# A change to a kernel

A Trainium2 kernel in Tile. Each change is traced through the code before it is run; then its result is given, and at the end why.

## The inputs

From the reference program:

~~~python
D_MODEL = 1024
BATCH = 1
SEQ = 1024
DEPTH = 1
CHUNK = 64
SUB = 16
N_SUB = CHUNK // SUB
EPS = 1e-6
A_HEADS = 8
A_DK = 128
A_KEY = A_HEADS * A_DK
A_DV = D_MODEL // A_HEADS
B_HEADS = 4
B_KEY = D_MODEL // 2
B_DK = B_KEY // B_HEADS
B_DV = D_MODEL // B_HEADS
B_RANK = 16
B_GATE_NORM = 16.0
C_HEADS = 8
C_DK = 128
C_KEY = C_HEADS * C_DK
C_DV = D_MODEL // C_HEADS
C_CONV = 4
C_QKV = 2 * C_KEY + D_MODEL
D_FF = 4 * D_MODEL
N_BRANCH = 3
SPLITS = (A_KEY, A_KEY, D_MODEL, D_MODEL,
          B_KEY, B_KEY, D_MODEL, B_RANK, D_MODEL,
          C_QKV, C_HEADS, C_HEADS, D_MODEL,
          N_BRANCH * D_MODEL)
N_IN = 2 * A_KEY + 2 * D_MODEL + 2 * B_KEY + 2 * D_MODEL + B_RANK + C_QKV + 2 * C_HEADS + D_MODEL + N_BRANCH * D_MODEL
_first_inputs = first_inputs
_narrow_inputs = first_inputs
D_MIX = D_MODEL
HEAD_DIM = 64
A_WIDTH = 3 * D_MIX // 8
A_HEADS_2 = A_WIDTH // HEAD_DIM
A_BLOCK = 128
B_WIDTH = 3 * D_MIX // 8
B_HEADS_2 = B_WIDTH // HEAD_DIM
def setup_inputs(seed=0):
    out = dict(first_inputs(seed))
    for name, value in second_inputs(seed + 1).items():
        if name != "x":
            out[name + "_2"] = value
    return out
def setup_inputs(seed=0):
    import zlib
    import numpy as np
    out = dict(_drawn_inputs(seed))
    spreads = {}
    factors = {'norm_mix_g_2': 8.0,
     'a_v_norm_g_2': 8.0,
     'a_spatial_w_2': 2.679,
     'a_spatial_b_2': 8.0,
     'b_conv_b_2': 8.0,
     'b_rg_w_2': 8.0,
     'b_rg_b_2': 64.0,
     'b_ig_w_2': 7.202,
     'b_ig_b_2': 64.0,
     'b_lambda_2': 4.785,
     'c_a_re_2': 64.0,
     'c_a_im_2': 39.048,
     'c_log_dt_2': 6.667,
     'c_b_re_2': 58.112,
     'c_b_im_2': 59.992,
     'c_c_re_2': 57.696,
     'c_c_im_2': 60.248,
     'c_glu_w_2': 7.092,
     'c_glu_b_2': 8.0,
     'mix_out_norm_g_2': 8.0,
     'norm_ffn_g_2': 8.0,
     'router_group_w_2': 4.708,
     'router_group_b_2': 8.0,
     'router_expert_w_2': 5.799,
     'router_expert_b_2': 64.0,
     'expert_w_gate_2': 4.708,
     'expert_w_up_2': 4.353,
     'expert_w_down_2': 4.366,
     'final_norm_g_2': 8.364}
    for name, (base, spread) in spreads.items():
        noise = np.random.default_rng([zlib.crc32(name.encode()), seed]).standard_normal(out[name].shape)
        drawn = base * np.exp(spread * noise) if base else spread * noise
        out[name] = jnp.asarray(drawn.astype(out[name].dtype))
    for name, factor in factors.items():
        out[name] = (out[name] * factor).astype(out[name].dtype)
    return out
~~~

## The kernel

This version passes the check below. Parts that the changes do not touch are left out, as marked.

~~~python
import math
from contextlib import ExitStack
import concourse.bass as bass
import concourse.tile as tile
from concourse import mybir
from concourse._compat import with_exitstack
import concourse._compat as _compat
def _quiet(msg, *args, **kwargs):
    pass
_compat.warn_once_per_call_stack = _quiet
_compat.log.warn_once_per_call_stack = _quiet
F32 = mybir.dt.float32
F32R = mybir.dt.float32r
I32 = mybir.dt.int32
U32 = mybir.dt.uint32
AF = mybir.ActivationFunctionType
OP = mybir.AluOpType
AX = mybir.AxisListType
# ... lines 19 to 22 left out
T = 1024
D = 1024
NT = 8
EPS = 1e-6
PASSES = ((0, 0), (0, 1), (1, 0))
ORDER = [4 * g + j for j in range(4) for g in range(4)]
def bcast_rows(ap, n, parts=128):
    return bass.AP(tensor=ap.tensor, offset=ap.offset, ap=[[0, parts], [1, n]])
class Kern:
    PRI, PRC = 4000, 8000
    AHEAD = 6
# ... lines 34 to 40 stand in the diff
        s.ctx, s.tc, s.nc, s.A, s.out, s.dbg = ctx, tc, tc.nc, A, out, dbg or {}
        s.clk = 0.0
        s.cst = ctx.enter_context(tc.tile_pool(name="cst", bufs=1))
        s.dr = ctx.enter_context(tc.tile_pool(name="dr", bufs=1, space=DRAM))
        s.pp = ctx.enter_context(tc.tile_pool(name="pp", bufs=1, space=PSUM))
    def emit(s, name, ap, view=None):
        if name in s.dbg:
            d = s.dbg[name]
# ... lines 49 to 63 left out
        return s.pp.tile([128, 512], F32, name="pl", tag="pl", bufs=2)
# ... lines 65 to 68 left out
    def consts(s):
        nc, cst = s.nc, s.cst
        with s.pool("cw") as w:
            fi = w.tile([128, 128], I32, name="fi")
            nc.gpsimd.iota(fi, pattern=[[1, 128]], base=0, channel_multiplier=0)
            pi = w.tile([128, 128], I32, name="pi")
            nc.gpsimd.iota(pi, pattern=[[0, 128]], base=0, channel_multiplier=1)
            xo = w.tile([128, 128], I32, name="xo")
# ... lines 77 to 79 left out
            df = w.tile([128, 128], I32, name="df")
# ... lines 81 to 109 left out
    def split(s, dst, src, n):
        s.nc.scalar.copy(dst[:, 0], src)
        s.nc.vector.tensor_sub(dst[:, 1], src, dst[:, 0].bitcast(F32))
    def piece(s, parts, k, at=None):
# ... lines 114 to 119 left out
        if at is None:
            at = s.wp, "wh", 3
        if isinstance(at, tuple):
            wp, tag, bufs = at
            w = wp.tile([128, 2, 512], F32R, name="wh", tag=tag, bufs=bufs)
        else:
            w = at
# ... lines 127 to 132 left out
    def wcols(s, ap, *ranges, at=(None,) * 4):
        v = ap.rearrange("(k p) n -> p k n", p=128)
        return [s.piece([v[:, 2 * kp:2 * kp + 2, a:a + n] for a, n in ranges], 2, at[kp])
# ... lines 136 to 139 left out
    def g_dense_ch(s, hT, W, evac, ths=(0, 1), ns=(0, 1)):
        acc = {}
        for kp in range(4):
            for n in ns:
                for th in ths:
# ... lines 145 to 147 left out
                    for k in range(2):
                        for i, (a, b) in enumerate(PASSES):
# ... lines 150 to 157 left out
    def g_dense_tok(s, hT, W, evac, tps=range(4)):
        acc = {}
        for kp in range(4):
            for tp in tps:
# ... lines 162 to 164 left out
                for j in range(2):
                    t = 2 * tp + j
                    for k in range(2):
                        for i, (a, b) in enumerate(PASSES):
# ... lines 169 to 188 left out
    def drive(s, blocks, queues):
        cur, state = None, [None] * len(queues)
        while True:
            best, moved = None, False
            for n, q in enumerate(queues):
                if state[n] is None:
# ... lines 195 to 198 left out
                if st[2] is not None:
# ... lines 200 to 202 left out
                if st[1] > s.clk:
                    best = st[1] if best is None else min(best, st[1])
                    continue
                w = next(st[0], False)
                if w is False:
# ... lines 208 to 214 left out
            if cur is None:
                for i, (ok, fn) in enumerate(blocks[:s.AHEAD]):
                    if ok is None or ok():
# ... lines 218 to 220 left out
            if cur is not None:
                if next(cur, False) is False:
                    cur = None
            elif best is not None:
# ... lines 225 to 228 left out
    def to_T(s, src, dst, t4):
        nc = s.nc
        for g in range(2):
            pt = s.psl()
            for k in range(4):
                nc.tensor.transpose(pt[:, k * 128:(k + 1) * 128],
                                    src[:, (4 * g + k) * 128:(4 * g + k + 1) * 128], s.ident)
            pv = pt.rearrange("p (k t) -> p k t", k=4)
            hi = dst[:, 0, 4 * g:4 * g + 4, t4 * 128:(t4 + 1) * 128]
            nc.scalar.copy(hi, pv)
            nc.vector.tensor_sub(dst[:, 1, 4 * g:4 * g + 4, t4 * 128:(t4 + 1) * 128], pv,
                                 hi.bitcast(F32))
    def phase0(s, hT):
        nc, A = s.nc, s.A
        g = s.wk.tile([128, D], F32, name="gain0", tag="Gc", bufs=1)
        nc.scalar.dma_start(g, bcast_rows(A["ln_mix_pre"], D))
        x = A["x"][0].rearrange("(t p) d -> t p d", p=128)
        def norm(t):
            xt = (s.wc, s.wk)[t % 2].tile([128, D], F32, name="xt", tag=("wc", "ia")[t % 2], bufs=3)
            nc.sync.dma_start(xt, x[t])
            h = s.wc.tile([128, D], F32, name="h0", tag="ic", bufs=4)
            r = s.wk.tile([128, 1], F32, name="r0", tag="css", bufs=3)
            nc.scalar.activation(h, xt, AF.Square, accum_out=r)
            s.rsqrt(r, r, 1.0 / D, EPS, 1)
# ... lines 253 to 255 left out
        for t in range(NT):
            nxt = norm(t + 1) if t < NT - 1 else None
            s.to_T(h, hT[t // 4], t % 4)
            h = nxt
# ... lines 260 to 263 left out
    def phase1(s):
# ... lines 265 to 267 left out
        yT_d = s.dr.tile([D, T], F32, name="yT_d")
# ... lines 269 to 283 left out
    def units(s, hT, w_in, yT_d):
# ... lines 285 to 289 left out
        on = s.on
        def ready(tag, n):
            return lambda: free[tag] >= n
        def flush(j):
            if {("A", 2 * j), ("A", 2 * j + 1), ("B", j), ("C", 2 * j), ("C", 2 * j + 1)} <= flag:
                QF.append(s.flush_y(j, yT_d))
# ... lines 296 to 306 left out
        def first():
# ... lines 308 to 310 left out
            W1 = s.wcols(w_in, (O["c_q"], 128), (O["c_k"], 128),
                         at=(V0[:, 0], V0[:, 1], (s.wk, "wa", 2), (s.wk, "wa", 2)))
            W2 = s.wcols(w_in, (O["a_q"], 128), (O["a_f"], 128), at=(None, None, None, (s.wk, "G", 2)))
# ... lines 314 to 322 left out
            QC.append(s.small1(hT, w_in, QB))
            yield from s.g_dense_ch(hT, W1, ev1, ths=(1,))
            P["q"], P["k"] = outs
            QC.append(s.chain_c(P, flush))
            yield from s.g_dense_ch(hT, W2, ev2, ths=(1,))
            QA.append(s.gla(qkf, ("A", 0), 0, 0, 128, 0, 0.5, True, flush))
        blocks.append((None, first))
        for j in range(4):
            for hh in range(2):
                h = 2 * j + hh
                P = dict(h=h, j=j, hh=hh) if h else P0
                def cqk(P=P, h=h):
# ... lines 335 to 339 left out
                    QC.append(s.chain_c(P, flush))
# ... lines 341 to 347 left out
                def aqf(h=h, j=j, hh=hh):
# ... lines 349 to 352 left out
                    QA.append(s.gla(qkf, ("A", h), j, hh * 128, 128, hh * 128, 0.5, True, flush))
# ... lines 354 to 357 left out
                if h:
                    blocks.append((ready("ic", 2), cqk))
                blocks.append((ready("ic", 1), cv))
                if hh == 0:
                    blocks.append((ready("V", 1), v))
                if h:
                    blocks.append((ready("ia", 3), aqf))
# ... lines 365 to 367 left out
            def bqk(j=j):
                free["ia"] -= 3
                qkf = yield from s.branch_b(hT, w_in, j)
                QA.append(s.gla(qkf, ("B", j), j, 0, 256, 0, 128.0 ** -0.5, False, flush))
            blocks.append((lambda: free["ia"] >= 3 and "fB" in flag, bqk))
            for e in range(2):
                blocks.append(gate(("GB", j, e), "G", O["b_g"] + j * 256 + e * 128,
                                   O["m"] + 1024 + j * 256 + e * 128,
                                   on["gla_onorm"][:, e * 128:(e + 1) * 128]))
            blocks.append((ready("V", 1), lambda v=v, j=j: v(j, O["b_v"], "VB")))
# ... lines 378 to 407 left out
        s.on = {}
# ... lines 409 to 412 left out
    def small1(s, hT, w_in, QB):
# ... lines 414 to 422 left out
        sm = s.wk.tile([32, T], F32, name="sm", tag="G", bufs=2)
        for th in range(2):
            ps = s.psl()
            for k in range(8):
                for i, (a, b) in enumerate(PASSES):
# ... lines 428 to 481 left out
        rw = s.wc.tile([64, 256], F32, name="rw", tag="oc", bufs=1)
# ... lines 483 to 485 left out
        QB.append(s.decay_b())
        yield 4.0
    def decay_b(s):
# ... lines 489 to 491 left out
        s.fB = s.dr.tile([4, 128, T], F32, name="fB")
        yield s.W_F0
        for h in range(4):
            f = s.wc.tile([128, T], F32, name="fb", tag="raw", bufs=s.B_RAW)
            fs = [f[:, th * 512:(th + 1) * 512] for th in range(2)]
            mn = []
            for th in range(2):
# ... lines 499 to 501 left out
                mn.append(wk.tile([128, 512], F32, name="gmn", tag="tmp2", bufs=2))
# ... lines 503 to 527 left out
    def finish(s, y, po, cs, dv, G, gc, rho, osc, first):
# ... lines 529 to 533 left out
        nc.vector.tensor_reduce(ss[:, :n], sq[:, :n * dv].rearrange("p (c d) -> p c d", c=n),
                                axis=AX.X, op=OP.add)
        r = wk.tile([128, 4], F32, name="orr", bufs=3)
        if rho is not None:
# ... lines 538 to 540 left out
        if rho is not None:
# ... lines 542 to 546 left out
        for i, c in enumerate(cs):
# ... lines 548 to 552 left out
        if not first:
            yv = y[:, cs[0]:cs[0] + n, gc:gc + dv]
            nc.gpsimd.tensor_add(yv, yv, tmp[:, :n * dv].rearrange("p (c d) -> p c d", c=n))
    def gla(s, qkf, key, j, vc, dv, gc, osc, first, flush):
# ... lines 557 to 582 left out
        while h <= 64:
# ... lines 584 to 613 left out
            nb = T // (2 * h)
# ... lines 615 to 643 left out
        V = s.V
        S = None
        n = 512 // dv
        last = key == ("B", 3)
        for c in range(8):
            if c % n == 0:
                po = s.pst() if last and c // n % 2 else s.pss()
            o = po[:, (c % n) * dv:(c % n + 1) * dv]
            v = V[:, c, vc:vc + dv]
            if c < 7:
# ... lines 654 to 656 left out
                if S is None:
# ... lines 658 to 661 left out
            s.mm(o, AT[:, c], v, stop=(S is None))
            if S is not None:
                s.mm(o, q[:, c * 128:(c + 1) * 128], S, start=False)
            S = S2[:, :dv]
            if c % n == n - 1:
                s.finish(s.yacc[j], po, list(range(c - n + 1, c + 1)), dv, G, gc, None, osc, first)
                yield s.W_S if last else s.W_FI
# ... lines 669 to 678 left out
        V = wk.tile([128, 8, 256], F32, name="V", tag="V", bufs=1)
# ... lines 680 to 682 left out
    def branch_a(s, h):
        nc, wk = s.nc, s.wk
        q = wk.tile([128, T], F32, name="aq", tag="ia", bufs=3)
        k = wk.tile([128, T], F32, name="ak", tag="ia", bufs=3)
        f = wk.tile([128, T], F32, name="af", tag="ia", bufs=3)
# ... lines 688 to 699 left out
    def branch_b(s, hT, w_in, j):
        nc, wk, O = s.nc, s.wk, s.OFF
        W = s.wcols(w_in, (O["b_q"] + j * 128, 128), (O["b_k"] + j * 128, 128))
        q = wk.tile([128, T], F32, name="bq", tag="ia", bufs=3)
        k = wk.tile([128, T], F32, name="bk", tag="ia", bufs=3)
        f = wk.tile([128, T], F32, name="bf", tag="ia", bufs=3)
# ... lines 706 to 710 left out
    def flush_y(s, j, yT_d):
# ... lines 712 to 715 left out
        for n in range(2):
            for g in range(2):
# ... lines 718 to 720 left out
                if j == 3:
                    if n == 0:
                        s.yT.append(s.htile("yT"))
                    hi = s.yT[g][:, 0, 6 + n]
                    nc.scalar.copy(hi, pt)
                    nc.vector.tensor_sub(s.yT[g][:, 1, 6 + n], pt, hi.bitcast(F32))
# ... lines 727 to 734 left out
    def conv_silu(s, R, ci, role):
        nc, wk = s.nc, s.wk
        acc = s.wc.tile([128, T], F32, name=f"cv_{role}", tag="ic", bufs=4)
        nc.scalar.activation(acc, R, AF.Copy, scale=s.cw[:, 3, ci:ci + 1])
        for i in range(1, 4):
            nc.vector.scalar_tensor_tensor(acc[:, i:], R[:, :T - i], s.cw[:, 3 - i, ci:ci + 1],
# ... lines 741 to 747 left out
    def conv_block(s, cis):
# ... lines 749 to 751 left out
        def ev(n, th, ps):
            if th == 0:
                R[n] = s.wc.tile([128, T], F32, name="raw", tag="raw", bufs=s.B_RAW)
            nc.scalar.copy(R[n][:, th * 512:(th + 1) * 512], ps)
            if th == 1:
                outs.append(s.conv_silu(R[n], cis[n], n))
        return outs, ev
    def tok_ss(s, src, keep, ss):
        nc, wk = s.nc, s.wk
        for g in range(2):
# ... lines 762 to 768 left out
            nc.vector.tensor_reduce(ss[:, 4 * g:4 * g + 4], sq.rearrange("p (c d) -> p c d", c=4),
                                    axis=AX.X, op=OP.add)
# ... lines 771 to 779 left out
        be = s.wc.tile([128, 8, 128], F32, name="be", tag="be", bufs=1)
# ... lines 781 to 835 left out
    def base_inverse(s):
# ... lines 837 to 840 left out
        X = s.wc.tile([128, 8, 32], F32, name="Xt", bufs=1)
# ... lines 842 to 853 left out
    def inverse(s, P):
# ... lines 855 to 859 left out
        X = s.wc.tile([128, 8, 128], F32, name="X", tag="br", bufs=1)
# ... lines 861 to 895 left out
        lo, up = slice(0, 64), slice(64, 128)
# ... lines 897 to 978 left out
        xt = pool.tile([128, D], F32, name="xr", tag="xr", bufs=2)
# ... lines 980 to 991 left out
    def phase2(s, yT_d, x1_d):
        nc, tc, A = s.nc, s.tc, s.A
        w = A["w_out"][0].rearrange("(k p) n -> p k n", p=128)
        yv = yT_d.rearrange("(k p) t -> p k t", p=128)
        hT = [None, None]
        with s.pool("pw", "right") as pw, s.pool("p2") as pl:
            yT = s.yT
            W = []
            for k in range(8):
# ... lines 1001 to 1003 left out
                for th in range(2 if k < 6 else 0):
                    lo = yT[th][:, 1, k].bitcast(F32)
# ... lines 1006 to 1025 left out
    def phase3(s, hT, x1_d, x2_d):
# ... lines 1027 to 1030 left out
        with s.pool("p3", "right") as pl, s.pool("p3a") as pa:
# ... lines 1032 to 1062 left out
            with s.pool("p3w", "right") as pw:
                at = ((pw, "wu", 8),) * 4
# ... lines 1065 to 1099 left out
    def s5_tables(s, pl):
        nc, A, cst = s.nc, s.A, s.cst
        V = nc.vector
        src = pl.tile([8, 3, 2, 64], F32, name="s5src")
        for i, n in enumerate(("c_a_re_2", "c_a_im_2")):
            nc.scalar.dma_start(src[:, i], A[n][0].rearrange("(g q) p -> q g p", g=2))
        ldt = pl.tile([8, 2], F32, name="ldt")
        nc.scalar.dma_start(ldt, A["c_log_dt_2"][0].rearrange("(g q) -> q g", g=2))
        V.tensor_copy(src[:, 2], ldt[:, :, None].to_broadcast([8, 2, 64]))
        pt = s.pst()
        for i in range(3):
            nc.tensor.transpose(pt[:, i * 8:(i + 1) * 8], src[:, i].rearrange("q g p -> q (g p)"),
# ... lines 1112 to 1114 left out
        are, aim, dt = k[:, 0], k[:, 1], k[:, 2]
# ... lines 1116 to 1119 left out
        V.tensor_scalar(t, th, 0.15915494309189535, None, op0=OP.mult)
        V.tensor_scalar(t, t, 12582912.0, None, op0=OP.add)
        V.tensor_scalar(t, t, 12582912.0, None, op0=OP.subtract)
# ... lines 1123 to 1129 left out
        V.scalar_tensor_tensor(em, t, 1.0, em, op0=OP.add, op1=OP.mult)
# ... lines 1131 to 1136 left out
        V.scalar_tensor_tensor(re1, c1, 1.0, em, op0=OP.add, op1=OP.mult)
        V.tensor_add(re1, re1, c1)
        V.scalar_tensor_tensor(im1, em, 1.0, sn, op0=OP.add, op1=OP.mult)
# ... lines 1140 to 1156 left out
        for n in (1, 2, 4):
            lo, hi = slice(1, n + 1), slice(n + 1, 2 * n + 1)
            bc = [P[:, i, n:n + 1].to_broadcast([128, n, 8]) for i in range(2)]
            s.cmul(P[:, 0, hi], P[:, 1, hi], P[:, 0, lo], P[:, 1, lo], bc[0], bc[1],
                   tmp[:, :8 * n].rearrange("p (a q) -> p a q", a=n))
        B = pl.tile([128, 4, 8, 16], F32, name="s5B")
        for i, n in enumerate(("c_b_re_2", "c_b_im_2")):
# ... lines 1164 to 1170 left out
        for i, n in enumerate(("c_c_re_2", "c_c_im_2")):
# ... lines 1172 to 1248 left out
    def phase4(s, hT, x2_d, x3_d, hn_d, next_pools):
        nc, tc, A = s.nc, s.tc, s.A
        pl = s.p4
        w = A["w_in_2"][0]
        GELU = AF.Gelu_apprx_tanh
        def t4(name):
            return pl.tile([128, T], F32, name=name, tag="q4", bufs=17)
        def e9(name, dt=F32):
            return s.p4e.tile([128, 2, 8, 144], dt, name=name, tag="e9", bufs=3)
        def load_cols(name, n, k=1):
            t = pl.tile([128, k, n], F32, name=name.replace("_2", "p"))
            for i in range(k):
                src = A[name][0] if k == 1 else A[name][0][i]
                nc.scalar.dma_start(t[:, i], src.rearrange("(m p) -> p m", p=128))
# ... lines 1263 to 1293 left out
        for i, n in enumerate(("b_rg_w_2", "b_ig_w_2")):
# ... lines 1295 to 1298 left out
        C = (s.wcols(w, (1536, 256), at=(None, None, None, first[0][0])),
# ... lines 1300 to 1314 left out
        s.dense_halves(hT, [C, (s.wcols(w, (768, 256), at=first[1] + first[2]), ev_b(0))])
# ... lines 1316 to 1320 left out
        hs.append(s.rglru(pl, t4, bx[2], 2, cw, cb, rgb, igb, m4, gw))
        s.dense_ch(hT, s.wcols(w, (1280, 256)), ev_b(4))
        for m in range(3):
            nc.vector.tensor_mul(hs[m], hs[m], bg[m])
            yB.append(hs[m])
# ... lines 1326 to 1344 left out
        for e in range(2):
            src = A["a_spatial_b_2"][0]
            nc.scalar.dma_start(bs[e * 64:(e + 1) * 64],
                                bass.AP(tensor=src.tensor, offset=src.offset + e * 128,
# ... lines 1349 to 1367 left out
        for m in range(3):
# ... lines 1369 to 1381 left out
            yA.append(u)
        s.project(t4, e9, yA, yB, yC, x2_d, x3_d, hn_d, next_pools)
    def rglru(s, pl, t4, x, m, cw, cb, rgb, igb, m4, gw):
# ... lines 1385 to 1388 left out
        for i in range(1, 4):
            nc.vector.scalar_tensor_tensor(xc[:, i:], x[:, :T - i], cw[:, 3 - i, c1], xc[:, i:],
# ... lines 1391 to 1411 left out
    def s5_front(s, pl, t4, e, cx):
        nc = s.nc
        V = nc.vector
# ... lines 1415 to 1420 left out
        X = e("s5X").rearrange("p a q n -> p (a q n)")[:, :2048].rearrange("p (g n) -> p g n", g=16)
        src = cxp_d.rearrange("g (q c) s n -> s c (g q) n", c=16)
        for st in range(8):
            nc.scalar.dma_start(X[(7 - st) * 16:(8 - st) * 16], src[st])
# ... lines 1425 to 1431 left out
        for i in range(2):
            for g4 in range(2):
                ps = s.psl()
                for qi in range(4):
                    q = g4 * 4 + qi
                    for g in range(2):
                        nc.tensor.matmul(ps[g * 64:(g + 1) * 64, qi * 128:(qi + 1) * 128],
                                         wt[:, i, q, g * 64:(g + 1) * 64], X[:, g * 8 + q],
# ... lines 1440 to 1452 left out
        V.tensor_tensor_scan(U[0], Rf, a, 0.0, op0=OP.mult, op1=OP.add)
        V.tensor_tensor_scan(U[1], Rf, b, 0.0, op0=OP.mult, op1=OP.add)
        S = []
        for i in range(2):
# ... lines 1457 to 1464 left out
            S.append(ov)
        def back(dcol, glb):
# ... lines 1467 to 1473 left out
            y_d = s.dr.tile([8, 16, 16, 128], F32, name="s5y_d")
            for g4 in range(4):
                ps = s.psl()
                for gi in range(4):
# ... lines 1478 to 1481 left out
                    nc.tensor.matmul(o, Tt[:, g], X[:, g], start=(gi == 0), stop=False,
# ... lines 1483 to 1488 left out
                nc.scalar.dma_start(y_d.rearrange("s c g n -> (s c) g n")[:, g4 * 4:g4 * 4 + 4], yo)
# ... lines 1490 to 1492 left out
            for g in range(2):
                yc = t4("s5yc")
                ycv = yc.rearrange("p (s n) -> p s n", s=8)
                for q in range(8):
                    nc.scalar.dma_start(ycv[q * 16:(q + 1) * 16],
                                        y_d.rearrange("s c g n -> g c s n")[g * 8 + q])
# ... lines 1499 to 1502 left out
                yg.append(yc)
            out = []
            for n in range(2):
                y = t4("s5out")
                yv = y.rearrange("p (n s) -> p s n", s=8)
                for th in range(2):
# ... lines 1509 to 1515 left out
                    V.scalar_tensor_tensor(yv[:, th * 4:(th + 1) * 4],
# ... lines 1517 to 1519 left out
                out.append(y)
            return out
        yield back
    def project(s, t4, e9, yA, yB, yC, x2_d, x3_d, hn_d, next_pools):
        nc, tc, A, pl = s.nc, s.tc, s.A, s.p4
        V = nc.vector
# ... lines 1526 to 1541 left out
        V.tensor_reduce(fold, s.ident.rearrange("p (j c) -> p c j", j=4)[:, :20], axis=AX.X, op=OP.add)
# ... lines 1543 to 1547 left out
        def normed(Y, k0, scale, mul):
            acc = t4("ysq")
            for i, y in enumerate(Y):
# ... lines 1551 to 1562 left out
            for k, y in enumerate(Y, k0):
                for th in range(2):
                    x = slice(th * 512, (th + 1) * 512)
                    hi = yT[th][:, 0, k]
                    nc.scalar.activation(hi, y[:, x], AF.Copy, scale=g[:, k:k + 1])
                    V.scalar_tensor_tensor(yT[th][:, 1, k], y[:, x], g[:, k:k + 1], hi.bitcast(F32),
# ... lines 1569 to 1575 left out
        def partial(ks, r):
            for cb in range(4):
                x = slice(cb * 256, (cb + 1) * 256)
                acc = [s.psd() for _ in range(4)]
                for kk in (ks[:2], ks[2:]):
# ... lines 1581 to 1583 left out
                    for t in range(8):
                        o = acc[t // 2][:, t % 2 * 256:(t % 2 + 1) * 256]
                        for n, k in enumerate(kk):
                            for i, (a, b) in enumerate(PASSES):
# ... lines 1588 to 1594 left out
        for t in range(8):
            o1.append(t4("o1"))
# ... lines 1597 to 1608 left out
        nc.scalar.dma_start(gn, bcast_rows(A["norm_ffn_g_2"], D))
        s.route_consts()
        H = {}
        def norm(t):
            with tc.high_priority(s.PRI):
                x = o1[t]
                nc.sync.dma_start(x3_d.rearrange("(t p) d -> t p d", p=128)[t], x)
# ... lines 1616 to 1618 left out
                s.rsqrt(rn[:, t:t + 1], ss, 1.0 / D, EPS, 1)
# ... lines 1620 to 1647 left out
        def tl(name, *shape, dt=F32):
            n = math.prod(shape)
            if off[1] is None or off[0] + n > 1024:
# ... lines 1651 to 1655 left out
            if len(shape) > 1:
                k = dict(zip("abc", shape))
# ... lines 1658 to 1660 left out
        with tc.manual_schedule(engines={PE}):
            for t in range(10):
                if t < 8:
                    x = o1[t]
                    for nh in range(2):
                        ps = s.psd()
                        for k in range(3):
                            for i, (a, b) in enumerate(PASSES):
# ... lines 1669 to 1686 left out
    def route_consts(s):
# ... lines 1688 to 1694 left out
        s.tokf = iota("tokf", 16, [[1024, 2], [128, 8]], 1, 1).rearrange("p (i t) -> p i t", i=2)
# ... lines 1696 to 1698 left out
        s.rest = mo.tile([128, 8], I32, name="rest")
    def route(s, lg, lo, hi, tl):
        nc, tc = s.nc, s.tc
        V = nc.vector
        n = hi - lo
# ... lines 1704 to 1707 left out
        def first_max(x, mx, oh):
            V.tensor_reduce(mx, x, axis=AX.X, op=OP.max)
            V.tensor_tensor(scr, x, mx[:, :, None].to_broadcast([128, n, 4]), op=OP.is_lt)
            V.scalar_tensor_tensor(scr, scr, 8.0, i4, op0=OP.mult, op1=OP.add)
            V.tensor_reduce(sc1, scr, axis=AX.X, op=OP.min)
            V.tensor_tensor(oh, i4, sc1[:, :, None].to_broadcast([128, n, 4]), op=OP.is_equal)
        gm, ohg = tl("gm", n), tl("ohg", n, 4)
        G = lg[:, lo:hi, 0:4]
# ... lines 1716 to 1720 left out
        V.tensor_reduce(gw, ge, axis=AX.X, op=OP.add)
        V.reciprocal(gw, gw)
        pr = tl("rpr", n, 16)
        V.tensor_mul(pr.rearrange("p t (g e) -> p t g e", g=4),
                     lg[:, lo:hi, 4:20].rearrange("p t (g e) -> p t g e", g=4),
                     ohg[:, :, :, None].to_broadcast([128, n, 4, 4]))
        es = tl("es", n, 4)
        V.tensor_reduce(es, pr.rearrange("p t (g e) -> p t e g", g=4), axis=AX.X, op=OP.add)
# ... lines 1729 to 1733 left out
        for oh, o in zip(OH, (o1, o2)):
# ... lines 1735 to 1737 left out
        M = tl("M", n, 16)
        V.tensor_add(M, OH[0], OH[1])
        C = tl("C", n + 1, 16)
        V.tensor_copy(C[:, 0], s.taken)
        for t in range(n):
            V.tensor_add(C[:, t + 1], C[:, t], M[:, t])
        yield
        ps = s.pss()
        nc.tensor.matmul(ps[:, 0:16 * n], s.gt, M.rearrange("p t e -> p (t e)"), start=True, stop=False)
        nc.tensor.matmul(ps[:, 0:16 * n], s.ones, C[:, :n].rearrange("p t e -> p (t e)"), start=False,
                         stop=True)
        if hi == 8:
            nc.tensor.matmul(ps[:, 128:144], s.ones, C[:, n], start=True, stop=True,
                             skip_group_check=True)
            s.cnt = s.mo.tile([128, 16], I32, name="cnt")
            V.tensor_copy(s.cnt, ps[:, 128:144])
            s.form = s.mo.tile([128, 16], I32, name="form")
# ... lines 1755 to 1763 left out
        dq = tl("dq", 2, n, dt=I32)
        df = tl("destf", 2, n)
        for i in range(2):
            V.tensor_mul(pr, OH[i], rk)
            V.tensor_reduce(df[:, i], pr, axis=AX.X, op=OP.add)
        V.tensor_copy(dq, df)
        di = tl("di", 2, 2 * n, dt=I32)
        dv = di.rearrange("p a (i t) -> p a i t", i=2)
        V.tensor_scalar(dv[:, 0], dq, 127, None, op0=OP.bitwise_and)
# ... lines 1773 to 1776 left out
        if lo == 0:
            s.table = s.pst()
        tb = s.table[:, :128]
        for i in range(2):
            HP = tl("HP", n, 128)
            HQ = tl("HQ", n, 128)
            for t in range(n):
# ... lines 1784 to 1786 left out
                V.tensor_scalar(HQ[:, t], s.iof, dc[:, 1, o:o + 1], s.tokf[:, i, lo + t:lo + t + 1],
                                op0=OP.is_equal, op1=OP.mult)
                nc.tensor.matmul(tb, HP[:, t], HQ[:, t], start=(lo == 0 and i == 0 and t == 0),
                                 stop=(hi == 8 and i == 1 and t == n - 1), skip_group_check=True)
        if hi == 8:
            s.slots = s.mo.tile([128, 128], I32, name="slots")
            V.tensor_scalar(s.slots, tb, -1.0, None, op0=OP.add)
        p = tl("rp", n)
        V.tensor_sub(p, m2, m1)
        nc.scalar.activation(p, p, AF.Exp)
        V.tensor_scalar(m1, p, 1.0, None, op0=OP.add)
# ... lines 1798 to 1805 stand in the diff
            for i in range(2):
                V.tensor_copy(gg[:, i, :, 0], s.gate[:, i])
                V.tensor_copy(gg[:, i, :, 1], s.gate[:, 1 - i])
            nc.sync.dma_start(s.gate_d.rearrange("(i t p) c -> p (i t) c", p=128, i=2),
                              gg.rearrange("p i t c -> p (i t) c"))
    def load(s, n, after=None):
        A, P = s.A, s.parts
        rows = lambda name, e: A[name][0][e].rearrange("(k p) n -> p k n", p=128)
        for kind, q, *i in list(s.at)[len(P):n]:
            late = len(P) % sum(s.B_RW) >= s.B_RW[0]
            i = i[0] if i else 0
            k = 4 if kind == "w" and i < 4 else 2
# ... lines 1818 to 1824 stand in the diff
                f, r = divmod(i, 2)
                vs = [rows(w, ORDER[q])[:, 4 * r:4 * r + 4, f * 256:(f + 1) * 256]
                      for w in ("expert_w_gate_2", "expert_w_up_2")]
            elif kind == "w":
                vs = [rows("expert_w_down_2", ORDER[q])[:, 2 * i - 8:2 * i - 6]]
            n1 = t.shape[-1] // max(len(vs), 1)
            for j, v in enumerate(vs):
                if after is not None:
                    s.nc.vector.tensor_copy(t[:, 0, j * n1:j * n1 + 1], after[:, 0:1])
                s.nc.sync.dma_start(t[..., j * n1:(j + 1) * n1], v)
            P.append(t)
    def part(s, *k):
        return s.parts[s.at[k]]
    def weight(s, q, i):
        if i < 16:
            return s.part("w", q, i // 4)[:, i % 4]
        k, nh = divmod(i - 16, 2)
        return s.part("w", q, 4 + k // 2)[:, k % 2, nh * 512:(nh + 1) * 512]
    def moe(s, hn_d, x3_d, y_d):
        nc, tc, A = s.nc, s.tc, s.A
        V = nc.vector
# ... lines 1846 to 1854 stand in the diff
            gf = pl.tile([128, D], F32, name="gf")
            nc.scalar.dma_start(gf, bcast_rows(A["final_norm_g_2"], D))
            def ss_rms(rs, x, junk):
                nc.scalar.activation(junk, x, AF.Square, accum_out=rs)
                s.rsqrt(rs, rs, 1.0 / D, EPS, 1)
            def put(x, idx):
                d = nc.gpsimd.indirect_dma_start(
                    out=s.out, out_offset=bass.IndirectOffsetOnAxis(ap=idx, axis=0), in_=x,
# ... lines 1863 to 1876 stand in the diff
            def fetch(e, b, x, full=False):
                n, o = x.shape[0], 8 * e + b
                nc.gpsimd.indirect_dma_start(
                    out=x, out_offset=None, in_=hn_d, in_offset=bass.IndirectOffsetOnAxis(
                        ap=(ifull if full else ia)[:n, o:o + 1], axis=0),
                    **({} if full else dict(bounds_check=T - 1, oob_is_err=False)))
            def gather(e, b, tag, bufs):
                x = pl.tile([128, D], F32, name="xg", tag=tag, bufs=bufs)
                fetch(e, b, x, True)
                return x
            def turn(x, xT):
                for g in range(2):
# ... lines 1889 to 1893 left out
                    hi = xT[:, 0, 4 * g:4 * g + 4]
                    nc.scalar.copy(hi, pv)
                    V.tensor_sub(xT[:, 1, 4 * g:4 * g + 4], pv, hi.bitcast(F32))
# ... lines 1897 to 1906 left out
                nc.scalar.copy(w[:, 0], x)
                (nc.gpsimd if i in s.POOLCUT else V).tensor_sub(w[:, 1], x, w[:, 0].bitcast(F32))
            def others(q, specs):
                E, adds = [], []
                for j, (_, b, half, _) in enumerate(specs):
                    if j == 2:
                        for add in adds:
# ... lines 1914 to 1925 stand in the diff
                    E.append((x, g))
                    adds.append(lambda x=x, y=y, g=g, m=m: V.scalar_tensor_tensor(
                        x, y, g[:m, 1:2], x, op0=OP.mult, op1=OP.add))
                return E, adds
# ... lines 1930 to 1945 stand in the diff
                        h = pl.tile([128, 10, 64], F32R, name="ehH", tag="ehH", bufs=1)
                        nc.scalar.copy(h[:, 4::5], s.ident.rearrange("p (a t) -> p a t", a=2))
                    else:
                        h = pl.tile([128, 2, 4, 128], F32R, name="ehT", tag="ehT", bufs=2)
                    B.append((xT, b, half, h, []))
                def bank(half, w):
                    return s.psd() if alone or not half else (s.pss, s.pst)[w]()
                def piece(i):
                    return ring[i % s.B_PC]
                def done(i):
# ... lines 1956 to 1958 left out
                    elif nxt is not None:
                        cut(nxt, n - 24)
                    for f in steps.get(i, ()):
                        f()
                def gate_up(blk, fh, k):
                    xT, _, half, _, P = blk
                    w = piece(8 * fh + k)
                    if len(P) == fh:
                        P.append(bank(half, fh))
# ... lines 1968 to 1971 left out
                    else:
                        for i, (a, c) in enumerate(PASSES):
                            nc.tensor.matmul(P[fh], xT[:, a, k], w[:, c], start=(k == 0 and i == 0),
                                             stop=(k == 7 and i == 2))
                def unit(blk, fh):
# ... lines 1977 to 1988 left out
                    def turned():
# ... lines 1990 to 2004 left out
                        hi, lo = [hT[:, 5 * fh + i:5 * fh + i + 3:2] if half else hT[:, i, 2 * fh:2 * fh + 2]
                                  for i in range(2)]
                        nc.scalar.copy(hi, pv)
                        V.tensor_sub(lo, pv, hi.bitcast(F32))
# ... lines 2009 to 2012 left out
                for blk in B:
                    for k in range(s.LEAD):
                        gate_up(blk, 0, k)
                        if blk is B[-1]:
# ... lines 2017 to 2029 left out
                def down(j, k, nh):
                    _, _, half, hT, _ = B[j]
                    if len(Q[j]) == nh:
                        Q[j].append(bank(half, nh))
                    w = piece(16 + 2 * k + nh)
                    for i, (a, c) in enumerate(PASSES):
# ... lines 2036 to 2039 left out
                for n, (k, nh) in enumerate(((0, 0), (1, 0), (0, 1), (1, 1), (2, 0), (2, 1), (3, 0), (3, 1))):
                    for j in range(len(B)):
                        down(j, k, nh)
                    done(16 + 2 * k + nh)
                    if n >= (s.T_B if alone else 1) and turns:
                        turns.pop(0)()
                if E:
                    for (_, b, half, _, _), p, (x, g) in zip(B, Q, E):
                        m = 64 if half else 128
# ... lines 2049 to 2060 stand in the diff
                    yo = pl.tile([m, D], F32, name="yo", tag="yoh" if half else "yo2", bufs=1 if half else 2)
                    nc.scalar.copy(yo[:, :512], p[0][:m])
                    V.tensor_copy(yo[:, 512:], p[1][:m])
                    o = ORDER[q] * 8 + b
                    d = nc.gpsimd.indirect_dma_start(
                        out=y_d, out_offset=bass.IndirectOffsetOnAxis(ap=ir[:m, o:o + 1], axis=0),
                        in_=yo, in_offset=None, bounds_check=2 * T - 1, oob_is_err=False)
                    tc.add_to_no_dep_group("y", d.ins)
                    tc.declare_no_dep(d.ins, group="y", reason="rows of y_d are disjoint")
            cnt, form = {}, {}
            X = [[pl.tile([128, D], F32, name="xg0")] for _ in range(1)] * 2
            xg2 = pl.tile([128, D], F32, name="xg2")
            X = [X[0] + [pl.tile([128, D], F32, name=f"xg1{i}"), xg2] for i in range(2)]
            def fetch_all(q):
                e, xs = ORDER[q], X[q % 2]
# ... lines 2076 to 2086 left out
            ring = [pl.tile([128, 2, 512], F32R, name=f"pc{i}") for i in range(s.B_PC)]
            def ready(q):
                turn(X[q % 2][0], XT)
            nop = lambda: None
            with tc.manual_schedule(engines={POOL, PE}):
                fetch_all(0)
                s.load(sum(s.B_RW), X[0][0])
                ready(0)
# ... lines 2095 to 2101 stand in the diff
                        fetch_all(q + 1)
                    c = cnt[q]
                    e = ORDER[q]
                    b0 = (XT, 0, False, nop)
                    b1 = (XT1, 1, False, lambda: turn(X[q % 2][1], XT1))
                    def later(b, last):
                        xs = [gather(e, b + i, "yo2", 2) for i in range(2)]
                        body(q, [(XT, b, False, lambda: turn(xs[0], XT)),
                                 (XT1, b + 1, False, lambda: turn(xs[1], XT1))],
                             nxt if last else q, tail if last else nop)
# ... lines 2112 to 2118 left out
                    def run(*specs):
                        return lambda: body(q, specs, nxt, tail)
                    def half(xT, i):
                        return xT, i, True, lambda: turn_half(X[q % 2][i], xT, 64 * (q % 2) if i == 2 else 0)
# ... lines 2123 to 2125 left out
    def main(s):
        nc, tc = s.nc, s.tc
        dt = lambda n, *sh: s.dr.tile(list(sh), F32, name=n)
        x3_d, hn_d = (dt(n, T, D) for n in ("x3_d", "hn_d"))
        y_d = dt("y_d", 2 * T, D)
        x1_d, x2_d = y_d[:T], y_d[T:]
        s.gate_d = dt("gate_d", 2 * T, 2)
        with ExitStack() as ds:
            s.c1 = ds.enter_context(s.pool("c1"))
            s.consts()
            s.wp = ds.enter_context(s.pool("wp"))
            s.hp = ds.enter_context(s.pool("hp"))
            yT_d = s.phase1()
            s.second(ds, yT_d, x1_d, x2_d, x3_d, hn_d, y_d)
    def second(s, ds, yT_d, x1_d, x2_d, x3_d, hn_d, y_d):
        with ExitStack() as es:
            s.mo = es.enter_context(s.pool("mo", "right"))
# ... lines 2143 to 2152 stand in the diff
                s.rw.append(es.enter_context(s.pool("rwa")))
                s.load(s.EARLY)
            with s.pool("p4e", "right") as s.p4e, s.pool("p4", "right") as s.p4:
                s.phase4(hT, x2_d, x3_d, hn_d, next_pools)
            s.rw.append(es.enter_context(s.pool("rwb")))
            s.moe(hn_d, x3_d, y_d)
_INS = [
# ... lines 2160 to 2168 left out
def kernel(**inputs):
# ... lines 2170 to 2179 left out
    out = nc.dram_tensor("out_0_dram", (1, T, D), F32, kind="ExternalOutput").ap()
# ... lines 2181 to 2185 left out
~~~

## The check

Each version is built for the chip and then run in the instruction-level simulator with its race detector on. The run must end, and the outputs must be finite and agree with the reference within bounds. A version can fail by a data race, a semaphore race, a deadlock, NaN or inf, wrong values, a read of memory that it has not written, or a refusal by the build. The simulator fills memory that was never written with NaN and refuses most reads of bytes that still belong to an earlier tile. Tile gives a tile its slot at its first write; tiles of one tag take their slots in the order in which the code first writes them, while other ready work may be reordered; a deadlock over slots is found when the kernel is built. The race detector takes semaphore waits and drains, with what follows from them, as order. Queue order serves between TensorE's matmuls and transposes, except in the row-tile case below; on another engine it does not order a compute instruction's write after an earlier compute instruction's read, whatever the distance. It also counts as data races, when nothing orders them, two engines on one PSUM bank and 32-partition quadrant, reads included; two matmuls from different row tiles of one tiling mode into one bank and quadrant; and two Pool instructions in which different Q7 cores both read or both write the same 16 partitions, the cores being counted from each operand's start partition. A wait on an engine's compute instruction covers its earlier compute instructions. Most reads of SBUF or PSUM bytes last written under another tensor's name are refused, padding included.

## Change 1, to the kernel above

~~~diff
--- before.py
+++ after.py
@@ -34,7 +34,7 @@
     W_Q0, W_LV, W_S, W_FI, W_T, W_H, W_BI = 2.79, 2.35, 1.0, 4.5, 1.69, 1.6, 40.0
     W_FL, W_PC, W_R, W_FB, W_F0, W_D = 15.6, 16.93, 1.0, 21.76, 20.0, 5.0
     B_RAW, B_TE, LATE, B_RW, ROUTE, EARLY = 2, 2, 2, (10, 4), 4, 6
-    F_G, F_A, F_T = 5, 15, ((2, 8, 14), (10, 16, 22))
+    F_G, F_A = 5, 15
     T_A, T_B, LEAD = 10, 2, 4
     POOLCUT, B_PC = (10, 13, 19, 22), 6
     def __init__(s, ctx, tc, A, out, dbg):
@@ -1798,8 +1798,7 @@
         V.reciprocal(m1, m1)
         V.tensor_mul(s.gate[:, 0, lo:hi], m1, gw)
         V.tensor_mul(s.gate[:, 1, lo:hi], s.gate[:, 0, lo:hi], p)
-        V.tensor_reduce(p, M.rearrange("p t (g e) -> p t e g", g=4)[:, :, 3], axis=AX.X, op=OP.add)
-        V.scalar_tensor_tensor(p, p, 1024.0, s.tokf[:, 0, lo:hi], op0=OP.mult, op1=OP.add)
+        V.scalar_tensor_tensor(p, M[:, :, 15], 1024.0, s.tokf[:, 0, lo:hi], op0=OP.mult, op1=OP.add)
         V.tensor_scalar(s.rest[:, lo:hi], p, -1.0, None, op0=OP.add)
         if hi == 8:
             gg = s.mo.tile([128, 2, 8, 2], F32, name="gg")
@@ -1818,7 +1817,7 @@
             t = s.rw[late].tile([128, k, 2048 // k], F32, name="part", tag="rw", bufs=s.B_RW[late])
             vs = []
             if kind == "x":
-                vs = [s.x3v[:, 2 * q - 24:2 * q - 22]]
+                vs = [s.x3v[:, 2 * q:2 * q + 2]]
             elif kind == "y":
                 vs = [s.yv[:, q::8]]
             elif kind == "w" and i < 4:
@@ -1846,9 +1845,8 @@
         with s.pool("me") as pl:
             ia, ir = pl.tile([128, 128], I32, name="ia"), s.slots
             ifull = pl.tile([128, 128], I32, name="ifull")
-            last = s.slots.rearrange("p (g e b) -> p g e b", g=4, e=4)[:, :, 3]
-            own, oth = [pl.tile([128, 4, 8], I32, name=n) for n in ("own", "oth")]
-            V.tensor_single_scalar(own, last, 2 * T - 1, op=OP.bitwise_and)
+            own, oth = [pl.tile([128, 8], I32, name=n) for n in ("own", "oth")]
+            V.tensor_single_scalar(own, s.slots[:, 120:], 2 * T - 1, op=OP.bitwise_and)
             V.tensor_single_scalar(oth, own, T, op=OP.bitwise_xor)
             for v, m in ((ifull, T - 1), (ia, 3 * T - 1), (ir, 4 * T - 1)):
                 V.tensor_single_scalar(v, s.slots, m, op=OP.bitwise_and)
@@ -1863,14 +1861,18 @@
                     in_offset=None, bounds_check=T - 1, oob_is_err=False)
                 tc.add_to_no_dep_group("out", d.ins)
                 tc.declare_no_dep(d.ins, group="out", reason="rows of the output are disjoint")
+            def yrows(t):
+                if t < 3:
+                    return s.part("y", t)
+                return s.part("w", 15, t - 3).rearrange("p k n -> p (k n)").rearrange("p (i n) -> p i n", i=2)
             def rest(t):
-                x, y = s.part("x", 12 + t // 2)[:, t % 2], s.part("y", t)
+                x, y = s.part("x", t // 2)[:, t % 2], yrows(t)
                 rs = []
                 def add():
                     for i in range(2):
                         V.scalar_tensor_tensor(x, y[:, i], s.gate[:, i, t:t + 1], x, op0=OP.mult, op1=OP.add)
                 def scale():
-                    rs.append(pl.tile([128, 1], F32, name="rs", tag="rs", bufs=4))
+                    rs.append(pl.tile([128, 1], F32, name="rs", tag="rs", bufs=6))
                     ss_rms(rs[0], x, y[:, 0])
                     V.scalar_tensor_tensor(x, x, rs[0], gf, op0=OP.mult, op1=OP.mult)
                 return add, scale, lambda: put(x, s.rest[:, t:t + 1])
@@ -1914,12 +1916,12 @@
                             add()
                         adds = []
                     m = 64 if half else 128
-                    o, c = ORDER[q] * 8 + b, ORDER[q] // 4
+                    o = ORDER[q] * 8 + b
                     y = pl.tile([m, D], F32, name="yr", tag="yo2", bufs=2)
                     g = pl.tile([128, 2], F32, name="gr", tag="gr", bufs=3)
-                    x = s.part("f", q)[:m, j] if j < 2 else pl.tile([m, D], F32, name="xr", tag="yo2", bufs=2)
-                    for d, src, i in ((x, x3_d, ifull[:m, o:o + 1]), (g[:m], s.gate_d, own[:m, c, b:b + 1]),
-                                      (y, y_d, oth[:m, c, b:b + 1])):
+                    x = s.part("f", 0)[:m, j] if j < 2 else pl.tile([m, D], F32, name="xr", tag="yo2", bufs=2)
+                    for d, src, i in ((x, x3_d, ifull[:m, o:o + 1]), (g[:m], s.gate_d, own[:m, b:b + 1]),
+                                      (y, y_d, oth[:m, b:b + 1])):
                         nc.gpsimd.indirect_dma_start(
                             out=d, out_offset=None, in_=src,
                             in_offset=bass.IndirectOffsetOnAxis(ap=i, axis=0))
@@ -1930,16 +1932,16 @@
             def body(q, specs, nxt, tail):
                 alone = len(specs) == 1
                 B, E, steps = [], [], {}
-                if q >= 12:
+                if q == 15:
                     def get():
                         e, adds = others(q, specs)
                         E.extend(e)
                         steps.setdefault(s.F_A, []).extend(adds)
                     steps = {s.F_G: [get]}
-                    if nxt != q:
-                        for j, at in enumerate(s.F_T):
-                            for f, n in zip(rest(2 * q - 24 + j), at):
-                                steps.setdefault(n, []).append(f)
+                    if nxt is None:
+                        for j, i in enumerate((0, 1, 5, 9, 13)):
+                            steps.setdefault(i, []).append(lambda j=j: nc.sync.dma_start(
+                                yrows(3 + j), s.yv[:, 3 + j::8]))
                 for xT, b, half, prep in specs:
                     prep()
                     if half:
@@ -2049,12 +2051,16 @@
                         for j in range(2):
                             xh = x[:, j * 512:(j + 1) * 512]
                             V.scalar_tensor_tensor(xh, p[j][:m], g[:m, 0:1], xh, op0=OP.mult, op1=OP.add)
-                        rs = pl.tile([128, 1], F32, name="rs", tag="rs", bufs=4)[:m]
+                        rs = pl.tile([128, 1], F32, name="rs", tag="rs", bufs=6)[:m]
                         junk = pl.tile([m, D], F32, name="junk", tag="yo2", bufs=2)
                         ss_rms(rs, x, junk)
                         V.scalar_tensor_tensor(x, x, rs, gf[:m], op0=OP.mult, op1=OP.mult)
                         o = ORDER[q] * 8 + b
                         put(x, ia[:m, o:o + 1])
+                    if nxt is None:
+                        for t in range(8):
+                            for f in rest(t):
+                                f()
                     return
                 for (_, b, half, _, _), p in zip(B, Q):
                     m = 64 if half else 128
@@ -2095,7 +2101,8 @@
                 for i in range(s.B_PC):
                     cut(0, i)
                 for q in range(16):
-                    s.load(s.at["w", q, 0] + sum(s.B_RW))
+                    n = 6 * q + sum(s.B_RW)
+                    s.load(n if q == 15 else min(n, s.at["y", 0]))
                     nxt = None if q == 15 else q + 1
                     tail = nop if q == 15 else (lambda: ready(q + 1))
                     if q < 15:
@@ -2143,10 +2150,9 @@
             hT = s.phase2(yT_d, x1_d)
             hT = s.phase3(hT, x1_d, x2_d)
             s.parts, s.rw, s.at = [], [], {}
-            for q in range(16):
-                for k in [("w", q, i) for i in range(6)] + ([] if q < 12 else [
-                        ("f", q), ("x", q), ("y", 2 * q - 24), ("y", 2 * q - 23)]):
-                    s.at[k] = len(s.at)
+            for k in [("w", q, i) for q in range(16) for i in range(6)] + [
+                    ("x", i) for i in range(4)] + [("f", 0)] + [("y", t) for t in range(3)]:
+                s.at[k] = len(s.at)
             s.x3v, s.yv = (v.rearrange("(n p) d -> p n d", p=128) for v in (x3_d, y_d))
             def next_pools():
                 ds.close()
~~~

### Trace

1. Hunks in order.
 - Constants: `F_T` goes.
 - `route`: `p` now comes from `M[:, :, 15]` instead of a reduce over the fourth expert of each group.
 - `load`: kind "x" slices `x3v[:, 2 * q:2 * q + 2]`.
 - `moe` head: `own`/`oth` become [128, 8] from `s.slots[:, 120:]`.
 - `rest`: new `yrows`; y comes from "y" parts for t < 3, else from parts ("w", 15, t-3). Tag "rs" goes from 4 to 6 bufs.
 - `others`: `s.part("f", 0)`, indices `b:b + 1`.
 - `body`: the combine runs only at q == 15; five sync DMAs at steps 0, 1, 5, 9, 13; `rest(0..7)` runs after the combine when `nxt is None`.
 - Load schedule and the `s.at` table change.

2. Which tokens each path owns. `ORDER[15]` = 4*3+3 = 15, and `o = ORDER[q] * 8 + b` = 120+b, so `slots[:, 120:]` column b is expert 15's block b. `own` is taken before the loop that masks `ir` (the same tile as `s.slots`) in place. An empty slot is -1: own = 2047, oth = 2047 ^ 1024 = 1023, both in bounds; its `ia` is -1 & 3071 = 3071, above T-1, and is dropped by `put`. A second-choice slot 1024+tok becomes tok under 3071, since that mask lacks bit 1024.

3. `rest` index. `tokf[:, 0, t]` starts from base 1, so p = tok + 1 + 1024*M15, then -1. A token without expert 15 gets tok; one with it gets at least 1024 and is dropped by `bounds_check=T - 1`. `M` is OH0+OH1, 0 or 1 per expert. `M[:, :, 15]` is [128, n], as are `p` and the tokf slice, all SBUF. `M` is still live, having been read by the removed reduce at the same place. The partition is exact: each output row has one writer.

4. Are all y rows there before `rest` reads them? For q = 12..14 E stays empty, so `if E:` is false and the code reaches the `y_d` scatter, which earlier served only q < 12. Masked `ir` for an empty slot is 4095, beyond 2T-1, and is dropped. So tokens without expert 15 have both rows written by q = 14. Expert 15's own rows are not written as y; those bytes are `x1_d, x2_d = y_d[:T], y_d[T:]`, slices of the same tensor written in phases 2 and 3. `rest` may compute on them, and their output is dropped. In `others`, `oth` rows belong to the other expert, with q < 15. No unwritten read.

5. The part table. 96 "w" parts, then x0..x3 = 96..99, f = 100, y0..y2 = 101..103. Loads at trip q reach 6q+14: q = 0 gives 14; q = 7 gives 56; q = 14 gives min(98, 101) = 98; q = 15 gives 104, all of them. Thus y0..y2 are issued only after q = 14's scatters in program order, and Tile's DRAM dependence holds them for those writes. The declared no-dep group is on the scatters; each read in `load` is outside it.

6. Slots. `late` is n % 14 >= 10. Parts 90..93 have residues 6..9 (first pool); 94..97 have 10..13 (second pool, 4 bufs); 98..103 have 0..5. At q = 15 the first pool holds 90..93 plus 98..103, exactly 10. Part 98 onward needs slots of 84..89, expert q = 14's weights. Body 14 cuts its pieces 6..23 (and 0..5 of q = 15 through `cut(nxt, n - 24)`), so those readers precede. At q = 14, x0 and x1 take slots of 82 and 83, weights of q = 13. Could `f` jam the order? It has no load (`vs = []`) and is first written at step 5, after y0..y2; ten tiles for ten slots leave it one whatever the order. No cycle.

7. Shapes. `k` is 2 for x, f, y: [128, 2, 1024]; `yv[:, 3 + j::8]` over 16 blocks gives 2: [128, 2, 1024]. Parts ("w", 15, 0..3) are [128, 4, 512]; `p k n -> p (k n)` then `i=2` gives [128, 2, 1024] on contiguous bytes. Part ("w", 15, 4) is already [128, 2, 1024]. All F32, under the tile's own name.

8. The riskiest access: overwriting weights of q = 15 while body 15 still needs them. `weight` maps pieces 4i..4i+3 to part i for i < 4, and 16..19 to part 4. Pieces enter `ring` by `cut`, six ahead (`B_PC` = 6). `done(i)` cuts piece i+6; its head is left out, but the printed `elif nxt is not None: cut(nxt, n - 24)` precedes `for f in steps.get(i, ())`, so the step follows the cut.
 - Step 0, part 0, pieces 0..3: cut before the body.
 - Step 1, part 1, last piece 7: cut by done(1).
 - Step 5, part 2, last piece 11: done(5).
 - Step 9, part 3, last 15: done(9).
 - Step 13, part 4, last 19: done(13). Piece 19 is in `POOLCUT`, so its residue is read by Pool as well.
 Each DMA therefore comes after the last reader in program order, and Tile makes it wait for the scalar, vector and Pool reads. Matmuls read `ring`, not the part.

9. Several bodies at q = 15. `later` passes `nxt if last else q`; a body that is not last has nxt = 15, adds no DMA, and recuts pieces 0..5 for the following body from intact parts. The last body has nxt None, takes the DMAs, and its `done` skips the tail cut. `rest` runs on the same condition, so once. The outer branch lines are left out; the removed code hung its `rest` calls on `nxt != q`, which for q = 15 is the same bodies.

10. Are the sync DMAs inside a branch legal? Tile's conditional blocks schedule what is inside as one unit. The lines that make the count values and the conditions are left out, so whether SP has its register there is not visible. No printed line restricts it; this remains the one unclosed doubt.

11. End of the last body. `add` reads y and writes x, `scale` writes junk to `y[:, 0]` after that read, `put` scatters x. Those are tracked tile accesses; of these, only the scatters to `out` share a no-dep group, and step 3 shows disjoint rows. Tag "rs" rotates 6 slots; each is consumed by the following multiply, so none waits on a later instruction. `s.gate` is the tile read earlier. `x` is part x(t//2)[:, t%2], `x3v` blocks 2q, 2q+1 = t: matched. The DMA engines page of the Trainium skill says a DMA that reads what an earlier one wrote needs its completion semaphore; Tile supplies it for the y loads of steps 0..13.

12. Combine at q = 15. `f` is `[:m, j]` for j < 2; a following body rewrites it after its scatter, a tracked write after read. Key 5 holds `get` and then the part 2 DMA; they touch different tiles. The removed `F_T` has no printed user left. No PSUM bank or matmul changes. "me" shrinks: own/oth lose 96 bytes each per partition, rs gains two small slots.

13. Weighing. No fault was followed to a failure. The riskiest access is the overwrite of ("w", 15, 0..4), closed by the cut-ahead count of six against steps 0, 1, 5, 9, 13. The residual doubt is sync-issued DMAs inside the conditional, plus the unseen branch lines. The forecast is that the version runs and agrees.

Verdict before the run: it passes the check (chance of passing: 80 in 100).

### Result

The version passed the check.

## Why change 1 passed

A near version deadlocked:

~~~text
DeadlockException: Deadlock detected!
Tile part_67326 (needed by I-67327, InstDMACopy from kernel.py::1833) is waiting for a slot of tag 'rw' of pool 'rwa' (bufs=10); all of that tag's slots are held by part_60851, part_60854, part_63455, part_63458, part_66067, part_66069, part_66071, part_66072, part_66074, part_66076.
Tile part_67334 (needed by I-67335, InstDMACopy from kernel.py::1833) is waiting for a slot of tag 'rw' of pool 'rwb' (bufs=4); all of that tag's slots are held by part_63461, part_63463, part_63465, part_63467.
If the tiles on a line above must be live at the same time, raise bufs= for their tag or give some of them another tag.
[cut]
~~~

From that version to this one:

~~~diff
--- before.py
+++ after.py
@@ -35,5 +35,5 @@
     W_FL, W_PC, W_R, W_FB, W_F0, W_D = 15.6, 16.93, 1.0, 21.76, 20.0, 5.0
     B_RAW, B_TE, LATE, B_RW, ROUTE, EARLY = 2, 2, 2, (10, 4), 4, 6
-    F_G, F_A, F_L = 5, 15, ()
+    F_G, F_A = 5, 15
     T_A, T_B, LEAD = 10, 2, 4
     POOLCUT, B_PC = (10, 13, 19, 22), 6
@@ -1862,6 +1862,10 @@
                 tc.add_to_no_dep_group("out", d.ins)
                 tc.declare_no_dep(d.ins, group="out", reason="rows of the output are disjoint")
+            def yrows(t):
+                if t < 3:
+                    return s.part("y", t)
+                return s.part("w", 15, t - 3).rearrange("p k n -> p (k n)").rearrange("p (i n) -> p i n", i=2)
             def rest(t):
-                x, y = s.part("x", t // 2)[:, t % 2], s.part("y", t)
+                x, y = s.part("x", t // 2)[:, t % 2], yrows(t)
                 rs = []
                 def add():
@@ -1936,6 +1940,7 @@
                     steps = {s.F_G: [get]}
                     if nxt is None:
-                        for i in s.F_L:
-                            steps.setdefault(i, []).append(lambda i=i: s.load(96 + i))
+                        for j, i in enumerate((0, 1, 5, 9, 13)):
+                            steps.setdefault(i, []).append(lambda j=j: nc.sync.dma_start(
+                                yrows(3 + j), s.yv[:, 3 + j::8]))
                 for xT, b, half, prep in specs:
                     prep()
@@ -2054,5 +2059,4 @@
                         put(x, ia[:m, o:o + 1])
                     if nxt is None:
-                        s.load(len(s.at))
                         for t in range(8):
                             for f in rest(t):
@@ -2148,5 +2152,5 @@
             s.parts, s.rw, s.at = [], [], {}
             for k in [("w", q, i) for q in range(16) for i in range(6)] + [
-                    ("x", i) for i in range(4)] + [("f", 0)] + [("y", t) for t in range(8)]:
+                    ("x", i) for i in range(4)] + [("f", 0)] + [("y", t) for t in range(3)]:
                 s.at[k] = len(s.at)
             s.x3v, s.yv = (v.rearrange("(n p) d -> p n d", p=128) for v in (x3_d, y_d))
~~~

The deciding rule, from the message: a new tile needs a free slot of its tag.

Slots were the easiest thing to break. After `s.load` at q = 15, parts up to 103 exist. By index modulo 14, `rwa` holds 90..93 and 98..103, ten of ten once part 100, `f`, has taken its slot at its first write in a body; `rwb` holds 94..97, four of four.

The near version listed eight y parts, so `s.load(len(s.at))` in the last body asked for 104..108. 104..107 fall in `rwa`, 108 in `rwb`. The message fits: `part_67326` waits on ten holders, `part_67334` on four, likely 104 and 108. Likely the holders stay held because other branch bodies at q = 15 also read the weights 90..95 and, in `rest` and `others`, also use 96..103; the branch lines are not printed.

This version stops at `("y", t) for t in range(3)`, and `yrows` returns `s.part("w", 15, t - 3)` for the rest, so the last body makes no new `rw` tile; `f`, already counted among the ten, only takes its slot at its first write. The overwrites sit at steps 0, 1, 5, 9, 13, where pieces through 3, 7, 11, 15, 19 have been cut; Tile orders each DMA after the cuts' reads.

The trace in hindsight. The forecast was right. Step 8 decided it for the data: with `B_PC` = 6, pieces 7, 11, 15 and 19 are cut at steps 1, 5, 9 and 13, and recounting agrees. Step 6 counted ten tiles for ten slots, which matches the holders in the message, but did not say that one more `rw` request in the last body would deadlock.



Step 8 rested on the left-out head of `done`, and step 9 on the left-out branch lines. The result settles step 10's doubt, sync DMAs in the last body, for build and simulator only; a chip run is not run.

To carry over. When late loads are added in a body built under several branches, count the slots of the tag still held there; if none is free, check that writing into an existing tile comes after the last read of each part.
